# A change to a kernel

A Trainium2 kernel in Tile. Each change is traced through the code before it is run; then its result is given, and at the end why.

## The inputs

From the reference program:

~~~python
D_MODEL = 1024
BATCH = 1
SEQ = 512
DEPTH = 2
CHUNK = 64
N_MIXERS = 2
HEAD_SIZE = 64
N_HEADS = D_MODEL // HEAD_SIZE
D_FF = 4 * D_MODEL
CONV_WIDTH = 3
D_DECAY_LORA = 64
D_AAA_LORA = 64
D_MV_LORA = 32
D_GATE_LORA = 160
N_CONV_LAYERS = (DEPTH + 1) // 2
N_RWKV_LAYERS = DEPTH // 2
N_VRES = max(N_RWKV_LAYERS - 1, 0)
N_MOD = 6
NORM_EPS = 1e-6
GN_EPS = 64e-5
N_A_LAYERS = DEPTH // 2
N_B_LAYERS = DEPTH - N_A_LAYERS
GDN_HEADS = 8
GDN_DK = 128
GDN_DV = 128
GDN_KDIM = GDN_HEADS * GDN_DK
GDN_VDIM = GDN_HEADS * GDN_DV
QKV_DIM = 2 * GDN_KDIM + GDN_VDIM
GDN_PROJ_DIM = QKV_DIM + GDN_VDIM + 2 * GDN_HEADS
CONV_WIDTH_2 = 4
SB_HEADS = 8
SB_DH = D_MODEL // SB_HEADS
SB_DIM = SB_HEADS * SB_DH
Q_BLOCK = 128
D_FF_2 = -(-8 * D_MODEL // (3 * 256)) * 256
EPS = 1e-6
_drawn_inputs = setup_inputs
def setup_inputs(seed=0):
    out = dict(first_inputs(seed))
    for name, value in second_inputs(seed + 1).items():
        if name != "x":
            out[name + "_2"] = value
    return out
def setup_inputs(seed=0):
    import zlib
    import numpy as np
    out = dict(_drawn_inputs(seed))
    spreads = {}
    factors = {'rw_w1': 8.0,
     'rw_w2': 8.0,
     'rw_a0': 7.363,
     'rw_a1': 7.137,
     'rw_a2': 7.176,
     'rw_k_k': 2.97,
     'rw_ln_w': 7.011,
     'rw_ln_b': 8.0,
     'attn_norm_2': 5.245,
     'ffn_norm_2': 5.213,
     'gdn_o_gain_2': 8.0,
     'kv_norm_2': 24.507,
     'k_gain_2': 24.186,
     'sb_q_gain_2': 23.656}
    for name, (base, spread) in spreads.items():
        noise = np.random.default_rng([zlib.crc32(name.encode()), seed]).standard_normal(out[name].shape)
        drawn = base * np.exp(spread * noise) if base else spread * noise
        out[name] = __import__('jax').numpy.asarray(drawn.astype(out[name].dtype))
    for name, factor in factors.items():
        out[name] = (out[name] * factor).astype(out[name].dtype)
    return out
~~~

## The kernel

This version passes the check below. Parts that the changes do not touch are left out, as marked.

~~~python
from contextlib import ExitStack
import numpy as np
import concourse.bass as bass
import concourse.tile as tile
from concourse import mybir
from concourse._compat import with_exitstack
F32 = mybir.dt.float32
F32R = mybir.dt.float32r
AF = mybir.ActivationFunctionType
ALU = mybir.AluOpType
P = 128
S = 512
D = 1024
KD = 8
# ... lines 15 to 17 left out
def _vec_names():
# ... lines 19 to 23 left out
    for i in range(2):
        for j in range(6):
            names.append(f"ada_b{i}{j}")
# ... lines 27 to 31 left out
    names.append("cc")
    return names
VEC = {n: i * KD for i, n in enumerate(_vec_names())}
NVEC = len(VEC) * KD
VEC_OG = NVEC
VEC_KG = NVEC + 1
VEC_QG = NVEC + 2
NVEC += 3
CST = {}
# ... lines 41 to 48 stand in the diff
NCST = _c
def _consts():
    c = np.zeros((P, NCST), np.float32)
    i = np.arange(P)
    def put(n, a):
        o, w = CST[n]
        c[:, o:o + w] = a
    blk = (i[:, None] // 64) == (i[None, :] // 64)
    put("ident", np.eye(P))
    put("bd1", blk)
# ... lines 59 to 78 stand in the diff
    kt = k // P
    return np.ascontiguousarray(w.reshape(kt, P, m // bc, bc).transpose(2, 1, 0, 3)).reshape(m // bc, P, kt * bc)
def _cols(*ws, width=P):
    n = ws[0].shape[1] // width
    return np.concatenate([w[:, j * width:(j + 1) * width] for j in range(n) for w in ws], axis=1)
def _feat(v):
    return np.asarray(v).reshape(KD, P).T
def layout(I):
    I = {k: np.asarray(v) for k, v in I.items()}
    A = {}
    A["x"] = np.ascontiguousarray(I["x"][0].T.reshape(KD, P, S).transpose(1, 0, 2))
    vec = np.zeros((P, NVEC), np.float32)
    def put(n, v):
        vec[:, VEC[n]:VEC[n] + KD] = _feat(v)
    for i in range(2):
        for j in range(2):
            put(f"norm_g{i}{j}", I["norm_g"][i, j])
# ... lines 96 to 158 left out
NRAW = 4
NSPL = 2
PSB = {"mm": 2, "pA": 2, "pB": 2, "pC": 1, "pO": 1}
class Ctx:
    pass
class Kern:
    def __init__(self, ctx, tc, A, out):
        self.ctx, self.tc, self.nc, self.A, self.out = ctx, tc, tc.nc, A, out
        self.const = ctx.enter_context(tc.tile_pool(name="const", bufs=1))
        self.wp = ctx.enter_context(tc.tile_pool(name="wp", bufs=3))
        self.pp = ctx.enter_context(tc.tile_pool(name="pp", bufs=1, space=bass.MemoryType.PSUM))
# ... lines 170 to 183 left out
    def C(self, n):
        if n in self.fill:
            return self.fill[n][:, :]
        o, w = CST[n]
        return self.cst[:, o:o + w]
    def V(self, n, k=None):
        o = VEC[n]
        return self.vec[:, o:o + KD] if k is None else self.vec[:, o + k:o + k + 1]
    def phase(self, name):
        st = ExitStack()
        self.tmp = st.enter_context(self.tc.tile_pool(name="t" + name, bufs=2))
        return st
    def t(self, pool, tag, shape=(P, S), dt=F32, bufs=None):
        if tag in ("c0", "c1", "c2"):
            bufs = 1
        return pool.tile(list(shape), dt, tag=tag, name=tag, bufs=bufs)
    def ps(self, tag):
        return self.pp.tile([P, S], F32, tag=tag, name=tag, bufs=PSB[tag])
    def psa(self, tag="pA"):
        return self.ps("pA")
    def psm(self):
        return self.ps("mm")
    def wstream(self, src, kt=KD):
        nc = self.nc
        for ap in src:
            raw = self.t(self.wp, "raw", (P, KD, P), F32, NRAW)
            rv = raw[:, :kt, :]
            nc.sync.dma_start(rv, ap.rearrange("p (k c) -> p k c", k=kt))
            yield self.wsplit(rv, kt)
# ... lines 213 to 217 left out
    def mm(self, w, ahi, alo, ps=None, kt=KD, start=True, stop=True, msz=P):
# ... lines 219 to 231 left out
        ps = [self.psm(), self.psm()]
# ... lines 233 to 241 left out
        for _ in range(n - 2):
            yield self.mm(next(ws), ahi, alo)
    def pmul(self, out, a, b, op=ALU.mult):
        self.nc.gpsimd.tensor_tensor(out, a, b, op)
# ... lines 246 to 272 left out
        ps = self.psa("adaps")
        for q in range(2):
            nc.tensor.matmul(ps[:, q:q + 1], acc[:, q * P:(q + 1) * P], self.C("one"), start=True, stop=True)
# ... lines 276 to 278 left out
        for _ in range(n):
# ... lines 280 to 290 left out
    def rstd(self, ps, eps, out=None, scale=-0.5, tag="t1"):
        nc = self.nc
        l = self.t(self.tmp, tag)
        nc.scalar.activation(l, ps, AF.Ln, bias=self.C(eps))
        r = out if out is not None else self.t(self.tmp, "t2" if tag == "t1" else "c2")
        nc.scalar.activation(r, l, AF.Exp, scale=scale)
# ... lines 297 to 300 left out
        nc.scalar.activation(t, r, AF.Square, scale=float(np.sqrt(0.5)))
        nc.vector.scalar_tensor_tensor(t, ps, eps, t, ALU.add, ALU.mult)
        nc.vector.scalar_tensor_tensor(r, t, 1.5, r, ALU.subtract, ALU.mult, reverse0=True)
        return r
    def norm_rstd(self, out=None):
        ps = self.psa("normps")
        self.nc.tensor.matmul(ps, self.C("onesD"), self.ss, start=True, stop=True)
        return self.rstd(ps, "eps6", out)
    def modulated(self, pool, i, j, tag, keep=None):
        nc = self.nc
        r = self.norm_rstd()
        sh, sc = self.mod[i][3 * j], self.mod[i][3 * j + 1]
        G = self.t(self.tmp, "G", (P, KD))
# ... lines 314 to 330 left out
    def add_x(self, ps, m, gate=None, last=None):
# ... lines 332 to 338 left out
    def conv_mixer(self):
        nc, A = self.nc, self.A
        with self.phase("cv"), self.tc.tile_pool(name="cv", bufs=1) as pool:
# ... lines 342 to 344 left out
            U = [pool.tile([P, S + 2], F32, name=f"cu{i}") for i in range(2)]
# ... lines 346 to 374 left out
        ws = self.tiles(self.wstream([self.A[name][b] for b in range(8)]), 8, yh, yl)
# ... lines 376 to 378 left out
    def out_proj2(self, name, pool, tag, Y, gate=None):
        src = self.A[name]
# ... lines 381 to 387 left out
        raw = self.t(self.wp, "raw", (P, KD, P), F32, NRAW)
# ... lines 389 to 394 left out
    def mlp(self, i):
        nc, A = self.nc, self.A
        with self.phase("mlp"), self.tc.tile_pool(name="mlp", bufs=1) as pool:
# ... lines 398 to 411 left out
            def down(q, g):
                ws = self.wstream([A["mw2"][(i * 4 + q) * 8 + b] for b in range(8)])
                for m in range(KD):
                    ps = self.mm(next(ws), *g)
# ... lines 416 to 422 left out
                prev = cur
            down(3, prev)
    def table(self, after=None, name="natural_log_exp_and_others"):
        if after is None:
            self.nc.scalar.preload_act_table_set(name)
# ... lines 428 to 487 stand in the diff
                self.rwkv_proj(pool, scr, mr, nrm)
            yk = outer.enter_context(tc.tile_pool(name="ry", bufs=1))
            Y = [self.t(yk, f"y{k}") for k in range(KD)]
            with self.phase("rb"), tc.tile_pool(name="rb", bufs=1) as pool:
                self.table(self.last_act)
                omk = self.t(pool, "omk", (P, KD))
                nc.vector.tensor_scalar(omk, self.V("k_a"), -1.0, 1.0, ALU.mult, ALU.add)
# ... lines 495 to 508 stand in the diff
    def rwkv_proj(self, pool, scr, mr, nrm):
        nc, A = self.nc, self.A
        tt, stt, ts = nc.vector.tensor_tensor, nc.vector.scalar_tensor_tensor, nc.vector.tensor_scalar
        act = nc.scalar.activation
        def T(tag, shape=(P, S), bufs=1):
            return self.t(pool, tag, shape, F32, bufs)
        rr = self.norm_rstd()
        sh, scl = self.mod[1][0], self.mod[1][1]
        G = self.t(self.tmp, "G", (P, KD))
        stt(G, scl, 1.0, self.V("norm_g10"), ALU.add, ALU.mult)
# ... lines 519 to 521 left out
        def mixk(j, k, hi, lo):
            t = self.t(self.tmp, "t3")
            stt(t, xx[k], self.V(f"mu{j}", k), h[k][:, 1:], ALU.mult, ALU.add)
# ... lines 525 to 535 left out
        def lora(j, c0, ns, ps, start=True, stop=True):
            w = []
            for n in ns:
                raw = self.t(self.wp, "raw", (P, KD, P), F32, NRAW)[:, :, :n]
# ... lines 540 to 566 left out
        def w2(m, c0):
            raw = self.t(self.wp, "raw", (P, KD, P), F32, NRAW).rearrange("p k c -> p (k c)")[:, :256]
# ... lines 569 to 593 left out
        ws = self.tiles(self.wstream(wk), 8, *mr)
        for m in range(2):
            kout(m, next(ws))
        pw = self.ps("pB")
        lora(1, 0, (P,), (pw,), stop=False)
        kout(2, next(ws))
        lora(4, P, (P,), (pw,), start=False)
        kout(3, next(ws))
        Tw, Ta = small(AF.Tanh, pw[0:64, :]), small(AF.Copy, pw[64:P, :])
        pg, pg2 = self.ps("pB"), self.ps("pC")
# ... lines 604 to 616 left out
        for m in range(5, 8):
            lora2(2 * m - 10)
            lora2(2 * m - 9)
            kout(m, next(ws))
        lora2(6)
        lora2(7)
        with ExitStack() as es:
            for i in sig:
                es.enter_context(self.tc.issue_after(i.ins))
            self.last_act = act(nrm[:, :, :], nrm[:, :, :], AF.Sqrt)
        nc.vector.reciprocal(nrm[:, :, :], nrm[:, :, :])
        ws = self.tiles(self.wstream(wv), 8, *mv)
        mix(0, mr)
        for m in range(KD):
            t = self.t(self.tmp, "t2")
# ... lines 632 to 655 stand in the diff
            for k in range(KD):
                if k == 4 and m < KD - 1:
                    wq.append(next(ws))
                for j, (a, b) in enumerate(((hi, mr[0]), (hi, mr[1]), (lo, mr[0]))):
# ... lines 660 to 671 stand in the diff
            nc.scalar.copy(v3(nb), nrm[:, m, :][:, :, None].to_broadcast([P, 8, 64]))
            cs = T("cs", (P, 8, 65))
            nc.vector.tensor_tensor_scan(f2(cs), f2(one65), f2(lw), 0.0, ALU.mult, ALU.add)
            mid = T("mid", (P, 8))
            nc.vector.tensor_copy(mid, cs[:, :, 32])
            yield
            pn = self.psa()
            for c in range(4):
                nc.tensor.transpose(pn[:, c * P:(c + 1) * P], nb[:, c * P:(c + 1) * P], self.C("ident"))
            yield
# ... lines 682 to 712 stand in the diff
            yield
# ... lines 714 to 842 stand in the diff
            act(sq, yps, AF.Square)
            yield
            yield
            yield
            pv = self.psm()
            mmul(pv, self.C("bdm"), sq, start=True, stop=True)
            yield
            rr = self.rstd(pv, "epsg", tag="c1")
            yield
            yield
            yc = self.t(self.tmp, "c0")
            tt(yc, yps, rr, ALU.mult)
            act(yc, yc, AF.Identity, bias=self.V("ln_b", m), scale=self.V("ln_w", m))
            yield
            yield
            self.pmul(yc, yc, bov, ALU.add)
            yield
            yield
            self.pmul(Y[m], g, yc)
        tc = self.tc
        seen = len(nc.cur_bb.bb.instructions)
# ... lines 864 to 900 stand in the diff
                    p = last.get(i.engine)
                    if p is not None:
# ... lines 903 to 908 stand in the diff
                                                                   space=bass.MemoryType.DRAM) as dp:
            rb = self.t(pool, "rfin")
            self.norm_rstd(rb)
            fa = self.t(pool, "fa", (P, KD))
            nc.vector.tensor_tensor(fa, self.V("final_g"), self.V("attn_norm0"), ALU.mult)
            ah, al = self.gained(pool, lambda k: fa[:, k:k + 1], "a")
            for k in range(KD):
                nc.vector.scalar_tensor_tensor(self.x[k], self.x[k], self.V("final_g", k), rb, ALU.mult, ALU.mult)
                self.sumsq(k, k == 0)
            r12 = self.t(pool, "r12")
            self.norm_rstd(r12)
            nc.vector.tensor_tensor(r12, r12, rb, ALU.mult)
# ... lines 921 to 928 left out
            pt = self.psa("gt")
            for c in range(4):
                nc.tensor.matmul(pt[:, c * 16:(c + 1) * 16], ab[:, c * P:(c + 1) * P], self.C("ident")[:16, :16],
                                 start=True, stop=True)
            nat = self.t(pool, "gnat", (P, 4, 16))
            nc.scalar.copy(nat, pt[:, :64].rearrange("p (c h) -> p c h", c=4))
            beta = self.t(pool, "beta", (P, 4, 8))
            self.sigmoid(beta, nat[:, :, 0:8])
            hd = self.t(pool, "hd", (P, 16))
# ... lines 938 to 944 left out
            pt = self.psa("gt")
            gf = g.rearrange("p c h -> p (c h)")
            nc.tensor.matmul(pt[:, 0:32], self.C("tri_incl"), gf, start=True, stop=True)
            nc.tensor.matmul(pt[:, 32:64], self.C("ones1"), gf, start=True, stop=True)
            ngc = self.t(pool, "ngc", (P, 4, 8))
            gc = pt[:, 0:32].rearrange("p (c h) -> p c h", c=4)
            nc.scalar.activation(ngc, gc, AF.Copy, scale=-1.0)
            kdc = self.t(pool, "kdc", (P, 4, 8))
            nc.vector.tensor_tensor(kdc, pt[:, 32:64].rearrange("p (c h) -> p c h", c=4), ngc, ALU.add)
            nc.scalar.activation(kdc, kdc, AF.Exp)
            pr = self.psa("gr")
            for c in range(4):
                nc.tensor.matmul(pr[0:8, c * P:(c + 1) * P], g[:, c, :], self.C("tri_incl"), start=True, stop=True)
            gcr = self.t(pool, "gcr", (8, S))
            nc.scalar.copy(gcr, pr[0:8, :])
            ber = self.t(pool, "ber", (8, S))
            self.sigmoid(ber, ab[0:8, :])
            rows = dp.tile([2, 8, S], F32, name="rows")
            nc.sync.dma_start(rows[0], gcr)
# ... lines 964 to 969 stand in the diff
            pads = {t: [self.t(pool, f"pad{t}{i}", (P, S + 3)) for i in range(1)] for t in "qkv"}
            for t in "qkv":
# ... lines 972 to 978 stand in the diff
        e = self.t(pool, tag, shape)
        nc.scalar.activation(e, z, AF.Abs)
        nc.scalar.activation(e, e, AF.Exp, scale=-1.0)
        nc.scalar.activation(e, e, AF.Ln, bias=self.C("one"))
        nc.vector.scalar_tensor_tensor(out, z, 0.0, e, ALU.max, ALU.add)
        return e
    def sigmoid(self, e, c, eng=None):
        nc = self.nc
        n = e.shape[0]
        (eng or nc.gpsimd).tensor_scalar(e, c, -40.0, None, ALU.max)
        nc.scalar.activation(e, e, AF.Exp, scale=-1.0)
        nc.scalar.activation(e, e, AF.Ln, bias=self.C("one")[:n])
        nc.scalar.activation(e, e, AF.Exp, scale=-1.0)
    def silu(self, pool, c):
# ... lines 993 to 999 stand in the diff
            return self.t(pool, tag, shape, F32, bufs)
        def v3(a):
            return a.rearrange("p (c t) -> p c t", c=4)
        gcb, beb = T("gcb"), T("beb")
        nc.sync.dma_start(gcb, rows[0, hd:hd + 1, :].to_broadcast([P, S]))
        nc.sync.dma_start(beb, rows[1, hd:hd + 1, :].to_broadcast([P, S]))
        egb = T("egb", bufs=2)
        nc.scalar.activation(egb, gcb, AF.Exp)
        tt(v3(gcb), v3(gcb), self.C("addm")[:, None, :].to_broadcast([P, 4, P]), ALU.add)
        Dm = T("Dm")
        for c in range(4):
            nc.scalar.activation(Dm[:, c * P:(c + 1) * P], gcb[:, c * P:(c + 1) * P], AF.Exp,
                                 bias=ngc[:, c, hd:hd + 1])
        s = {}
        for t in "qkv":
            ps = self.mm(next(ws), ah, al)
# ... lines 1016 to 1023 left out
            if t != "v":
# ... lines 1025 to 1028 left out
                rr = self.rstd(pn, "eps6")
                stt(c, c, 128.0 ** -0.5 if t == "q" else 1.0, rr, ALU.mult, ALU.mult)
        ps = self.mm(next(ws), ah, al)
# ... lines 1032 to 1037 left out
        LT, At = T("LT"), T("At", bufs=2)
        pk, pq = self.psa("pk"), self.psa("pq")
        for c in range(4):
            sl = slice(c * P, (c + 1) * P)
            nc.tensor.matmul(pk[:, sl], k[:, sl], kb[:, sl], start=True, stop=True)
            nc.tensor.matmul(pq[:, sl], k[:, sl], q[:, sl], start=True, stop=True)
        tt(At, pq, Dm, ALU.mult)
        tt(v3(Dm), v3(Dm), self.C("strict")[:, None, :].to_broadcast([P, 4, P]), ALU.mult)
        stt(LT, pk, -1.0, Dm, ALU.mult, ALU.mult)
        pk, pv = self.psa("pkt"), self.psa("pvt")
        kd, bv = T("kd", bufs=2), T("bv", bufs=2)
        for c in range(4):
            sl = slice(c * P, (c + 1) * P)
            nc.tensor.transpose(pk[:, sl], k[:, sl], self.C("ident"))
            nc.tensor.transpose(pv[:, sl], v[:, sl], self.C("ident"))
        for c in range(4):
            sl = slice(c * P, (c + 1) * P)
            nc.scalar.activation(kd[:, sl], pk[:, sl], AF.Copy, scale=kdc[:, c, hd:hd + 1])
            nc.scalar.activation(bv[:, sl], pv[:, sl], AF.Copy, scale=beta[:, c, hd:hd + 1])
# ... lines 1057 to 1070 stand in the diff
            sl = slice(c * P, (c + 1) * P)
            pp = self.ps("pC")
            pr, pu, pS = pp[:, 0:P], pp[:, P:2 * P], pp[:, 2 * P:3 * P]
            if c > 0:
                nc.tensor.matmul(pr, ke[:, sl], Sst, start=True, stop=True)
                rhs = T("rhs", (P, P), 2)
                tt(rhs, bv[:, sl], pr, ALU.subtract)
            else:
                rhs = bv[:, sl]
            nc.tensor.matmul(pu, XT[:, c], rhs, start=True, stop=True)
            U = T("U", (P, P), 2)
            nc.scalar.copy(U, pu)
            if c < 3:
                nc.tensor.matmul(pS, kd[:, sl], U, start=True, stop=True)
                Sn = T("S", (P, P), 2)
# ... lines 1086 to 1100 left out
        rr = self.rstd(pn, "eps6", tag="c1")
        tt(o, o, rr, ALU.mult)
        stt(o, o, self.vec[:, VEC_OG:VEC_OG + 1], z, ALU.mult, ALU.mult)
    def ffn(self, i, last=False):
        nc, A = self.nc, self.A
        with self.phase("ffn"), self.tc.tile_pool(name="ffn", bufs=1) as pool:
            rb = self.t(pool, "rb")
            ah, al = self.gained(pool, lambda k: self.V(f"ffn_norm{i}", k), "a")
            self.norm_rstd(rb)
            ws = self.tiles(self.wstream([A["fgu"][i * 44 + b] for b in range(44)]), 44, ah, al)
            def up(n):
                hh, hl = self.acts(pool, "g", bufs=2)
                for m in range(n):
                    pg, pu = next(ws), next(ws)
# ... lines 1115 to 1126 left out
            def down(q, g):
                n = FCH[q][1]
                o = offs[i * 3 + q]
                src = A["fdn"][o:o + n * P * D].rearrange("(b p c) -> b p c", b=8, p=P)
# ... lines 1131 to 1144 left out
    def sb(self):
        nc, A, tc = self.nc, self.A, self.tc
        with self.phase("sb"), tc.tile_pool(name="sb", bufs=1) as pool:
# ... lines 1148 to 1156 left out
            O = [self.t(pool, f"o{k}") for k in range(KD)]
# ... lines 1158 to 1161 left out
    def sb_head(self, pool, h, ws, ka, qa, rb, qg, O):
        nc = self.nc
        tt, stt = nc.vector.tensor_tensor, nc.vector.scalar_tensor_tensor
        def T(tag, shape=(P, S), bufs=1):
            return self.t(pool, tag, shape, F32, bufs)
        def normed(ps, tag, gain):
# ... lines 1168 to 1173 left out
            rr = self.refine(self.rstd(pn, "eps6"), pn, 1e-6)
            stt(a, a, gain, rr, ALU.mult, ALU.mult)
            return a
        R = self.t
        k = normed(self.mm(next(ws), *ka), "sk", self.vec[:, VEC_KG:VEC_KG + 1])
        ps = self.mm(next(ws), *ka)
# ... lines 1180 to 1185 left out
            nc.tensor.transpose(pv[:, sl], v[:, sl], self.C("ident"))
# ... lines 1187 to 1195 left out
            pz = self.ps("pB")
# ... lines 1197 to 1230 left out
        on = (lambda n: phases is None or n in phases)
# ... lines 1232 to 1288 left out
~~~

## The check

Each version is built for the chip and then run in the instruction-level simulator with its race detector on. The run must end, and the outputs must be finite and agree with the reference within bounds. A version can fail by a data race, a semaphore race, a deadlock, NaN or inf, wrong values, a read of memory that it has not written, or a refusal by the build. The simulator fills memory that was never written with NaN and refuses most reads of bytes that still belong to an earlier tile. Tile gives a tile its slot at its first write; tiles of one tag take their slots in the order in which the code first writes them, while other ready work may be reordered; a deadlock over slots is found when the kernel is built.

## Change 1, to the kernel above

~~~diff
--- before.py
+++ after.py
@@ -41,8 +41,8 @@
 _c = 0
 for _n, _w in (
     ("ident", 128), ("bd1", 128), ("hsel", 2), ("bdc", 128), ("bdm", 128),
-    ("strict_bd", 128), ("incl_st", 64), ("addm", 128), ("strict", 128), ("tri_incl", 128), ("suffix", 128),
-    ("lv2", 128), ("lv4", 128), ("lv8", 128), ("lv16", 128), ("lv32", 128), ("id64", 64), ("lc1", 64),
+    ("ms", 128), ("addm", 128), ("strict", 128), ("tri_incl", 128), ("suffix", 128),
+    ("lv16", 64), ("lv32", 64),
     ):
     CST[_n] = (_c, _w)
     _c += _w
@@ -59,20 +59,15 @@
     put("hsel", blk[:, ::64])
     put("bdc", np.eye(P) - blk / 64.0)
     put("bdm", blk / 64.0)
-    put("strict_bd", blk & (i[:, None] < i[None, :]))
-    put("incl_st", (i[:, None] % 64) <= i[None, :64])
+    put("ms", np.concatenate([(i[:, None] % 64) < i[None, :64], (i[:, None] % 64) <= i[None, :64]], axis=1))
     put("addm", np.where(i[None, :] >= i[:, None], 0.0, NEG))
     put("strict", i[:, None] < i[None, :])
     put("tri_incl", i[:, None] <= i[None, :])
     put("suffix", i[:, None] > i[None, :])
-    for b in (1, 2, 4, 8, 16, 32):
-        same = (i[:, None] // (2 * b)) == (i[None, :] // (2 * b))
-        m = same & ((i[:, None] // b) % 2 == 1) & ((i[None, :] // b) % 2 == 0)
-        if b > 1:
-            put(f"lv{b}", m)
-        else:
-            put("lc1", m.T[:, :64] + m.T[:, 64:])
-    put("id64", np.eye(P)[:, :64] + np.eye(P)[:, 64:])
+    j = i[:64]
+    for b in (16, 32):
+        m = (j[:, None] // (2 * b) == j[None, :] // (2 * b)) & ((j[:, None] // b) % 2 == 1) & ((j[None, :] // b) % 2 == 0)
+        put(f"lv{b}", np.concatenate([m, m]))
     return c
 def _blocks(w, bc=P):
     k, m = w.shape
@@ -428,60 +423,96 @@
         else:
             with self.tc.issue_after(after.ins):
                 self.nc.scalar.preload_act_table_set(name)
-    def inv_steps(self, pool, L1, LT, LB, n, XF, top, bufs=2):
-        nc = self.nc
-        tt = nc.vector.tensor_tensor
-        X = self.t(pool, "ivX", (P, n, 64), bufs=bufs)
-        XT = self.t(pool, "ivXT", (P, n, 64), bufs=bufs)
+    def inv_scratch(self, dp, n, bufs=2):
+        nc = self.nc
+        sc = []
+        z = self.t(self.wp, "raw", (P, KD, P), F32, NRAW).rearrange("p k c -> p (k c)")[:64, :65]
+        nc.gpsimd.memset(z, 0.0)
+        for i in range(bufs):
+            d1 = dp.tile([n * 65 * 64], F32, name=f"ivd{i}")
+            d2 = dp.tile([n * 65 * 64], F32, name=f"ive{i}")
+            nc.sync.dma_start(d2[:].rearrange("(n p c) -> p n c", n=n, p=64), z[:, None, :].to_broadcast([64, n, 65]))
+            sc.append((d1, d2))
+        return sc
+    def inv_blocks(self, pool, sc, LT, n):
+        nc = self.nc
+        d1, d2 = sc
+        nm = 4 * n
+        def diag(d):
+            return d[:].rearrange("(u z) -> u z", z=1040)[:, 0:1024].rearrange("u (r k) -> u r k", k=64)[:, :, 0:16]
+        def full(d):
+            return d[:].rearrange("(c z) -> c z", z=65 * 64)[:, 0:4096].rearrange("c (p k) -> p c k", k=64)
+        two = isinstance(LT, list)
+        for i, L in enumerate(LT if two else [LT]):
+            nc.sync.dma_start(full(d1)[:, 4 * i:4 * i + 4] if two else full(d1), L)
+        M = self.t(pool, "ivM", (nm, 16, 16))
+        nc.sync.dma_start(M, diag(d1))
+        X16 = self.t(pool, "ivX16", (nm, 16, 16))
+        T16 = self.t(pool, "ivT16", (nm, 16, 16))
+        yield None
+        nc.gpsimd.memset(X16, 0.0)
+        nc.gpsimd.memset(X16.rearrange("p i j -> p (i j)")[:, 0:256:17], 1.0)
+        for j in range(15):
+            k = 15 - j
+            self.pmul(T16[:, :k, :j + 1], M[:, j, j + 1:][:, :, None].to_broadcast([nm, k, j + 1]),
+                      X16[:, j, :j + 1][:, None, :].to_broadcast([nm, k, j + 1]))
+            self.pmul(X16[:, j + 1:, :j + 1], X16[:, j + 1:, :j + 1], T16[:, :k, :j + 1], ALU.add)
+            yield None
+        nc.sync.dma_start(diag(d2), X16)
+        X = self.t(pool, "ivX", (P, 4, 64) if two else (64, n, 64))
+        if two:
+            for i in range(2):
+                nc.sync.dma_start(X[64 * i:64 * i + 64], full(d2)[:, 4 * i:4 * i + 4])
+        else:
+            nc.sync.dma_start(X, full(d2))
+        yield X
+    def inv128(self, pool, sc, LT, XF):
+        nc = self.nc
+        tt, mmul = nc.vector.tensor_tensor, nc.tensor.matmul
+        LO, HI = slice(0, 64), slice(64, P)
+        X = None
+        for X in self.inv_blocks(pool, sc, [LT[r, :, r] for r in (LO, HI)], 8):
+            pass
+        XT = self.t(pool, "ivXT", (P, 4, 64))
         def flip(o, i):
             nc.vector.transpose(o.rearrange("p n c -> p (n c)"), i.rearrange("p n c -> p (n c)"))
-        def halves(ps):
-            v = ps.rearrange("p (e n c) -> p e n c", e=2, n=n)
+        def bank():
+            v = self.ps("pB").rearrange("p (e n c) -> p e n c", e=2, n=4)
             return v[:, 0], v[:, 1]
-        self.pmul(XT, L1, self.C("id64")[:, None, :].to_broadcast([P, n, 64]), ALU.add)
-        flip(X, XT)
-        yield
-        yield
-        b = 2
-        while b <= 32:
-            pt, p2 = halves(self.ps("pB"))
-            msk = self.C(f"lv{b}").rearrange("p (h c) -> p h c", h=2)[:, None, :, :].to_broadcast([P, n, 2, 64])
-            T = self.t(pool, "ivT", (P, n, 2, 64))
-            for q in range(n):
-                nc.tensor.matmul(pt[:, q], LB[:, q], X[:, q], start=True, stop=True)
-            yield
-            tt(T, pt[:, :, None, :].to_broadcast([P, n, 2, 64]), msk, ALU.mult)
-            yield
-            for q in range(n):
-                nc.tensor.matmul(p2[:, q], T[:, q].rearrange("p h c -> p (h c)"), XT[:, q], start=True, stop=True)
-            yield
-            if b == 32 and top == 64:
-                p1, pe = halves(self.ps("pB"))
-                for q in range(n):
-                    nc.tensor.matmul(p1[0:64, q], XT[0:64, q], T[0:64, q, 0, :], start=True, stop=True)
-                tt(X[0:64], X[0:64], p1[0:64], ALU.add)
-            if b < 32:
+        flip(XT, X)
+        for b in (16, 32):
+            pt, p2 = bank()
+            for r in (LO, HI):
+                for q in range(4):
+                    mmul(pt[r, q], LT[r, q, r], X[r, q], start=True, stop=True)
+            Tm = self.t(pool, "ivT", (P, 4, 64))
+            tt(Tm, pt, self.C(f"lv{b}")[:, None, :].to_broadcast([P, 4, 64]), ALU.mult)
+            for r in (LO, HI):
+                for q in range(4):
+                    mmul(p2[r, q], Tm[r, q], XT[r, q], start=True, stop=True)
+            if b == 16:
                 tt(XT, XT, p2, ALU.add)
                 flip(X, XT)
             else:
-                for h in range(2):
-                    pr = slice(64 * h, 64 * h + 64)
-                    tt(XF[pr, :, pr], XT[pr], p2[pr], ALU.add)
-            yield
-            b *= 2
-        if top == 64:
-            for q in range(n):
-                nc.tensor.matmul(p1[64:P, q], LT[0:64, q, 64:P], X[0:64, q], start=True, stop=True)
-            nc.scalar.copy(X[64:P], p1[64:P])
-            for q in range(n):
-                nc.tensor.matmul(pe[0:64, q], X[64:P, q], XF[64:P, q, 64:P], start=True, stop=True)
-            nc.scalar.copy(XF[0:64, :, 64:P], pe[0:64])
+                p1, pe = bank()
+                for q in range(4):
+                    mmul(p1[LO, q], XT[LO, q], Tm[LO, q], start=True, stop=True)
+                tt(X[LO], X[LO], p1[LO], ALU.add)
+                for r in (HI, LO):
+                    tt(XF[r, :, r], XT[r], p2[r], ALU.add)
+        for q in range(4):
+            mmul(p1[HI, q], LT[LO, q, HI], X[LO, q], start=True, stop=True)
+        nc.scalar.copy(X[HI], p1[HI])
+        for q in range(4):
+            mmul(pe[LO, q], X[HI, q], XF[HI, q, HI], start=True, stop=True)
+        nc.scalar.copy(XF[LO, :, HI], pe[LO])
     def rwkv(self):
         nc, A, tc = self.nc, self.A, self.tc
         with ExitStack() as outer:
             dp = outer.enter_context(tc.tile_pool(name="rd", bufs=1, space=bass.MemoryType.DRAM))
             scr = {n: [dp.tile([P, S], F32, name=f"s{n}{m}") for m in range(KD)] for n in "kvwag"}
             keep = outer.enter_context(tc.tile_pool(name="rk", bufs=1))
+            sc = self.inv_scratch(dp, 8)
             nrm = self.t(keep, "nrm", (P, KD, 8))
             mr = self.acts(keep, "mr")
             with self.phase("ra"), tc.tile_pool(name="ra", bufs=1) as pool:
@@ -495,14 +526,7 @@
                 one65 = self.t(pool, "one65", (P, 8, 65))
                 nc.gpsimd.memset(one65, 1.0)
                 nc.gpsimd.memset(one65[:, :, 0:1], 0.0)
-                bds, q = {}, 0
-                for n in ("A", "B", "K", "V", "NB", "NK", "X", "S", "U"):
-                    bds[n] = [self.t(pool, f"bd{n}{i}", (P, 1 if n in "SU" else 4, 2, 64))
-                              for i in range(1 if n in "BK" else 2)]
-                    for z in bds[n]:
-                        (nc.vector if q % 2 else nc.gpsimd).memset(z, 0.0)
-                        q += 1
-                self.wkv(pool, self.wstream([A["rkv"][b] for b in range(8)]), mr, scr, bds, nrm, omk, one65, Y)
+                self.wkv(pool, self.wstream([A["rkv"][b] for b in range(8)]), mr, scr, sc, nrm, omk, one65, Y)
                 self.sqtag = "c0"
                 self.out_proj2("rwo", keep, "mr", Y, self.mod[1][2])
                 self.sqtag = "t0"
@@ -632,24 +656,22 @@
             nc.scalar.copy(t, next(ws))
             nc.sync.dma_start(scr["v"][m], t)
             gate2(m)
-    def wkv(self, pool, ws, mr, scr, bds, nrm, omk, one65, Y):
+    def wkv(self, pool, ws, mr, scr, sc, nrm, omk, one65, Y):
         nc = self.nc
         tt, stt, ts = nc.vector.tensor_tensor, nc.vector.scalar_tensor_tensor, nc.vector.tensor_scalar
         act, mmul = nc.scalar.activation, nc.tensor.matmul
         DEC = float(np.exp(-0.5))
         pr, un, wq = {}, {}, [next(ws)]
+        LO, HI = slice(0, 64), slice(64, P)
+        half = (LO, HI)
         def T(tag, shape=(P, S), bufs=1):
             return self.t(pool, tag, shape, F32, bufs)
         def v3(t):
             return t.rearrange("p (c t) -> p c t", c=8)
         def f2(t):
             return t.rearrange("p c t -> p (c t)")
-        def diag(u, n, src):
-            z = bds[n][u % len(bds[n])]
-            for h in range(2):
-                p = slice(64 * h, 64 * h + 64)
-                (nc.scalar.copy if h else nc.vector.tensor_copy)(z[p, :, h, :], src[p])
-            return z.rearrange("p c h t -> p c (h t)")
+        def hc(t):
+            return t.rearrange("p (n c) -> p n c", c=64)
         def proj(m):
             hi, lo = wq.pop()
             ps = pr[m, "r"] = self.psm()
@@ -660,12 +682,14 @@
                     mmul(ps, a[:, k, :], b[k], start=k == 0 and j == 0, stop=k == KD - 1 and j == 2)
                     yield
         def factors(m):
-            k, a, v = T("ldk"), T("lda", bufs=2), T("ldv", bufs=2)
+            k, a, v = T("ldk"), T("lda"), T("ldv", bufs=2)
             lw = T("ldw", (P, 8, 65))
             nc.gpsimd.memset(lw[:, :, 0:1], 0.0)
             nc.sync.dma_start(lw[:, :, 1:65], v3(scr["w"][m][:]))
             for t, n in ((k, "k"), (a, "a"), (v, "v")):
                 nc.sync.dma_start(t, scr[n][m])
+            yield
+            yield
             yield
             yield
             nb = T("nb")
@@ -682,31 +706,34 @@
             self.pmul(cs, cs, mid[:, :, None].to_broadcast([P, 8, 65]), ALU.subtract)
             kk = nb
             stt(kk, k, self.V("k_k", m), pn, ALU.mult, ALU.mult)
-            k2 = T("k2", bufs=2)
+            k2 = T("k2")
             act(k2, a, AF.Identity, scale=self.V("k_a", m), bias=omk[:, m:m + 1])
             yield
             yield
             self.pmul(k2, k2, k)
-            fc = T("fc", (P, 8), 2)
+            fc, fe = T("fc", (P, 8)), T("fe", (64, 2, 8), 3)
             tt(fc[:, 0:7], cs[:, 0:7, 64], cs[:, 1:8, 0], ALU.subtract)
             ep = lw
             act(ep, cs, AF.Exp, scale=-DEC)
             yield
             yield
             em = cs[:, :, 1:65]
-            act(fc[:, 0:7], fc[:, 0:7], AF.Exp, scale=-DEC)
             act(em, em, AF.Exp, scale=DEC)
+            for h in range(2):
+                act(fe[:, h, 0:7], fc[half[h], 0:7], AF.Exp, scale=-DEC)
             self.pmul(a, kk, a)
-            ar = T("ar", (P, 8, 2, 64), 2)
+            ar, bk = T("ar", (P, 8, 2, 64), 2), T("bk", (P, 8, 2, 64), 2)
             stt(ar[:, :, 0, :], v3(kk), -1.0, ep[:, :, 0:64], ALU.mult, ALU.mult)
             yield
             yield
-            self.pmul(v3(a), v3(a), em)
-            r = T("rr")
+            self.pmul(bk[:, :, 0, :], v3(a), em)
+            yield
+            yield
+            r = nb
             nc.scalar.copy(r, pr.pop((m, "r")))
-            yield
-            yield
+            self.pmul(bk[:, :, 1, :], v3(k2), em)
             tt(ar[:, :, 1, :], v3(r), ep[:, :, 1:65], ALU.mult)
+            pr[m] = bk, v, ar, fe
             yield
             yield
             stt(r, r, self.V("r_k", m), k2, ALU.mult, ALU.mult)
@@ -714,129 +741,139 @@
             pb = self.psa("pb")
             mmul(pb, self.C("bd1"), r, start=True, stop=True)
             yield
-            self.pmul(v3(k2), v3(k2), em)
-            bov = T("bov", bufs=2)
+            bov = pr[m, "o"] = T("bov", bufs=3)
             tt(bov, pb, v, ALU.mult)
-            pr[m] = a, k2, v, ar, fc, bov
-            yield
-            yield
-            yield from gram(2 * m, a, k2, ar)
-            for _ in range(8):
-                yield
-            yield from gram(2 * m + 1, a, k2, ar)
-        def gram(u, a, k2, ar):
-            c4 = slice(4 * (u % 2), 4 * (u % 2) + 4)
-            sbd4 = self.C("strict_bd").rearrange("p (h t) -> p h t", h=2)[:, None, :, :].to_broadcast([P, 4, 2, 64])
-            inc4 = self.C("incl_st")[:, None, :].to_broadcast([P, 4, 64])
-            LT, MakT = T("LT", (P, 4, P), 2), T("MakT", (P, 4, P), 3)
-            MrbT, MrkT = T("MrbT", (P, 4, 64), 3), T("MrkT", (P, 4, 64), 3)
-            L1 = T("L1", (P, 4, 64), 2)
-            for n, src, dA, dR in (("B", a, LT, MrbT), ("K", k2, MakT, MrkT)):
-                z = diag(u, n, v3(src)[:, c4, :])
-                yield
-                pg = self.psa("pg")
+            yield
+        def gram(u):
+            bk, ar = pr[u // 2][0], pr[u // 2][2]
+            c0 = 4 * (u % 2)
+            LB, G = T("LB", (64, 8, 2, 64), 3), T("G", (P, 8, 2, 64), 3)
+            un[u] = LB, G
+            pg = [None, None]
+            yield
+            for h in range(3):
+                if h < 2:
+                    pg[h] = self.psa("pg")
+                    for c in range(4):
+                        mmul(pg[h][:, c * P:(c + 1) * P], bk[half[h], c0 + c].rearrange("p a t -> p (a t)"),
+                             ar[half[h], c0 + c].rearrange("p a t -> p (a t)"), start=True, stop=True)
+                yield
+                if h < 2:
+                    ms = self.C("ms")[:, None, :].to_broadcast([P, 4, P])
+                    for o, r in ((LB, LO), (G, HI)):
+                        tt(o[r, 4 * h:4 * h + 4].rearrange("p c a t -> p c (a t)"),
+                           pg[h][r].rearrange("p (c x) -> p c x", c=4), ms[r], ALU.mult)
+                yield
+        def blocks(u):
+            un[u, "q"] = self.inv_blocks(pool, sc[u % 2], un[u][0][:, :, 0, :], 8)
+            for X in un[u, "q"]:
+                if X is not None:
+                    un[u, "X"] = X
+                yield
+        def inverse(u):
+            LB, X = un[u][0], un[u, "X"]
+            XT, XF = T("ivXT", (64, 8, 64)), T("XF", (64, 8, 64), 2)
+            un[u, "XF"] = XF
+            nc.vector.transpose(f2(XT), f2(X))
+            yield
+            yield
+            for b in (16, 32):
+                pt = hc(self.ps("pB"))
+                for q in range(8):
+                    mmul(pt[LO, q], LB[:, q, 0, :], X[:, q], start=True, stop=True)
+                yield
+                Tm = T("ivT", (64, 8, 64))
+                tt(Tm, pt[LO], self.C(f"lv{b}")[LO, None, :].to_broadcast([64, 8, 64]), ALU.mult)
+                yield
+                p2 = hc(self.ps("pB"))
+                for q in range(8):
+                    mmul(p2[LO, q], Tm[:, q], XT[:, q], start=True, stop=True)
+                yield
+                if b == 16:
+                    tt(XT, XT, p2[LO], ALU.add)
+                    nc.vector.transpose(f2(X), f2(XT))
+                else:
+                    tt(XF, XT, p2[LO], ALU.add)
+                yield
+        def copies(u):
+            bk, v, ar = pr[u // 2][:3]
+            G = un[u][1]
+            c0 = 4 * (u % 2)
+            for h in range(2):
+                nc.scalar.copy(G[LO, 4 * h:4 * h + 4], ar[half[h], c0:c0 + 4])
+                yield
+                yield
+            NN = un[u, "N"] = T("NN", (P, 8, 64), 2)
+            UV, SV = un[u, "UV"], un[u, "SV"] = T("UV", (P, 8, 64), 2), T("SV", (P, 8, 64), 2)
+            yield
+            pt = hc(self.psa("pt"))
+            for h in range(2):
                 for c in range(4):
-                    mmul(pg[:, c * P:(c + 1) * P], z[:, c], ar[:, c4][:, c].rearrange("p a t -> p (a t)"),
+                    nc.tensor.transpose(pt[:, 4 * h + c], bk[half[h], c0 + c].rearrange("p a t -> p (a t)"),
+                                        self.C("ident")[half[h], half[h]])
+            yield
+            nc.scalar.copy(NN, pt)
+            yield
+            pt = hc(self.psa("pt"))
+            for h in range(2):
+                for c in range(4):
+                    mmul(pt[HI, 4 * h + c], v3(v)[half[h], c0 + c], self.C("bdc")[half[h], half[h]],
                          start=True, stop=True)
-                yield
-                p4 = pg.rearrange("p (c a t) -> p c a t", c=4, a=2)
-                if n == "B":
-                    tt(L1, p4[:, :, 0, :], self.C("lc1")[:, None, :].to_broadcast([P, 4, 64]), ALU.mult)
-                tt(dA.rearrange("p c (h t) -> p c h t", h=2), p4[:, :, 0:1, :].to_broadcast([P, 4, 2, 64]), sbd4,
-                   ALU.mult)
-                tt(dR, p4[:, :, 1, :], inc4, ALU.mult)
-                yield
-                yield
-            un[u] = LT, L1, MakT, MrbT, MrkT
-        def inverse(u):
-            LT, L1 = un[u][:2]
-            XF = bds["X"][u % 2].rearrange("p c h t -> p c (h t)")
-            yield from self.inv_steps(pool, L1, LT, LT, 4, XF, 32, 1)
-        def copies(u):
-            a, k2, v, ar = pr[u // 2][:4]
-            un[u, "A"] = diag(u, "A", ar[:, 4 * (u % 2):4 * (u % 2) + 4, 0, :])
-            V = un[u, "V"] = T("V", (P, 4, 64), 2)
-            yield
-            for src, n in ((a, "NB"), (k2, "NK"), (v, "V")):
-                pt = self.psa("pt")
-                z = bds[n][u % 2]
-                for c in range(2):
-                    o, i = pt[:, c * P:(c + 1) * P], src[:, (2 * (u % 2) + c) * P:(2 * (u % 2) + c + 1) * P]
-                    if n == "V":
-                        mmul(o, i, self.C("bdc"), start=True, stop=True)
-                    else:
-                        nc.tensor.transpose(o, i, self.C("ident"))
-                yield
-                p4 = pt[:, 0:256].rearrange("p (c h f) -> p c h f", c=2, h=2)
-                for e in range(2):
-                    for h in range(2):
-                        p, pe = slice(64 * h, 64 * h + 64), p4[64 * e:64 * e + 64, :, h, :]
-                        nc.scalar.copy(z[p, e::2, h, :], pe)
-                        if n == "V":
-                            nc.scalar.copy(V[p, e::2, :], pe)
-                yield
-                yield
-                yield
+            yield
+            nc.scalar.copy(UV[HI], pt[HI])
+            yield
+            yield
+            nc.scalar.copy(SV[HI], pt[HI])
+            yield
         def chain(u):
-            MakT, MrbT, MrkT = un[u][2:]
-            ar, fc = pr[u // 2][3:5]
-            V, A = un[u, "V"], un[u, "A"]
-            XF, VB, NB, NK = (bds[n][u % 2].rearrange("p c h t -> p c (h t)") for n in ("X", "V", "NB", "NK"))
+            LB, G = un[u]
+            NN, UV, SV, XF = un[u, "N"], un[u, "UV"], un[u, "SV"], un[u, "XF"]
+            fe = pr[u // 2][3]
             if u % 2 == 0:
                 pr["y", u // 2] = self.ps("pO")
-                pr["S"] = None
             yps = pr["y", u // 2]
             late = []
             for c in range(4):
                 cg = 4 * (u % 2) + c
                 pp = self.ps("pC")
-                pr1, pu, pS = pp[:, 0:64], pp[:, 64:P], pp[:, P:P + 64]
-                if cg > 0:
-                    S0, S0b = pr["S"]
-                    mmul(pr1, A[:, c], S0, start=True, stop=False)
-                mmul(pr1, MakT[:, c], V[:, c], start=cg == 0, stop=True)
-                yield
-                rhs = T("rhs", (P, 64), 2)
+                pr1, pu, pS = (hc(pp[LO, i * P:(i + 1) * P]) for i in range(3))
+                K = slice(0, P) if cg else HI
+                for h in range(2):
+                    mmul(pr1[:, h], G[K, 4 * h + c, 0, :], SV[K, 4 * h + c, :], start=True, stop=True)
+                yield
+                rhs = T("rhs", (64, 2, 64), 2)
                 nc.scalar.copy(rhs, pr1)
                 yield
-                mmul(pu, XF[:, c], rhs, start=True, stop=True)
-                yield
-                U, Ub = T("U", (P, 64), 2), bds["U"][cg % 2][:, 0]
-                nc.vector.tensor_copy(U, pu)
                 for h in range(2):
-                    nc.scalar.copy(Ub[64 * h:64 * h + 64, h], pu[64 * h:64 * h + 64])
-                f = fc[:, cg:cg + 1]
-                if 0 < cg < 7:
-                    Sf = T("Sf", (P, 64))
-                    act(Sf, S0, AF.Copy, scale=f)
+                    mmul(pu[:, h], XF[:, 4 * h + c], rhs[:, h], start=True, stop=True)
+                yield
+                nc.vector.tensor_copy(UV[LO, c::4, :], pu)
                 yield
                 if cg < 7:
-                    mmul(pS, NK[:, c], V[:, c], start=True, stop=False)
-                    mmul(pS, NB[:, c], U, start=False, stop=True)
-                def out(c=c, cg=cg, Ub=Ub, S0b=S0b if cg else None):
-                    yo = yps[:, cg * 64:(cg + 1) * 64]
-                    mmul(yo, VB[:, c], MrkT[:, c], start=True, stop=False)
-                    if cg > 0:
-                        mmul(yo, S0b, ar[:, cg, 1, :], start=False, stop=False)
-                    mmul(yo, Ub.rearrange("p h t -> p (h t)"), MrbT[:, c], start=False, stop=True)
+                    for h in range(2):
+                        mmul(pS[:, h], NN[:, 4 * h + c], UV[:, 4 * h + c], start=True, stop=True)
+                def out(c=c, cg=cg, K=K):
+                    for h in range(2):
+                        yo = yps[half[h], cg * 64:(cg + 1) * 64]
+                        mmul(yo, SV[K, 4 * h + c, :], G[K, 4 * h + c, 1, :], start=True, stop=False)
+                        mmul(yo, UV[LO, 4 * h + c, :], LB[:, 4 * h + c, 1, :], start=False, stop=True)
                 late.append(out)
                 if cg > 0:
                     while late:
                         late.pop(0)()
                 yield
                 if cg < 7:
-                    Sn = T("S", (P, 64), 2)
+                    f = fe[:, :, cg:cg + 1].to_broadcast([64, 2, 64])
+                    Sn = SV[LO, c + 1::4, :] if c < 3 else un[u + 1, "SV"][LO, 0::4, :]
                     if cg > 0:
-                        stt(Sn, pS, f, Sf, ALU.mult, ALU.add)
+                        Sa = T("Sa", (64, 2, 64))
+                        tt(Sa, pS, SV[LO, c::4, :], ALU.add)
+                        tt(Sn, Sa, f, ALU.mult)
                     else:
-                        ts(Sn, pS, f, None, ALU.mult)
-                    Snb = bds["S"][cg % 2][:, 0]
-                    for h in range(2):
-                        nc.scalar.copy(Snb[64 * h:64 * h + 64, h], Sn[64 * h:64 * h + 64])
-                    pr["S"] = Sn, Snb.rearrange("p h t -> p (h t)")
+                        tt(Sn, pS, f, ALU.mult)
                 yield
         def norm(m):
-            yps, bov = pr["y", m], pr[m][5]
+            yps, bov = pr["y", m], pr[m, "o"]
             g = T("ldg")
             nc.sync.dma_start(g, scr["g"][m])
             sq = self.t(self.tmp, "c1")
@@ -864,37 +901,34 @@
         last = {}
         engines = (nc.tensor.engine, nc.vector.engine, nc.scalar.engine, nc.gpsimd.engine)
         nosync = mybir.DependencyInfo(mybir.DependencyClass.NoSync, mybir.DependencyReason.DATA)
-        def step(g):
-            if g is None:
-                return None
-            return g if next(g, self) is not self else None
-        NU = 2 * KD
         W = 12
-        G = C = K = I = R = N = None
-        projs = [proj(m) for m in range(KD)]
-        for s in range(-2 * W - 5 - 24, NU * W + 8):
-            u, o = s // W, s % W
-            if o == 0:
-                C = chain(u) if 0 <= u < NU else None
-                K = copies(u + 1) if 0 <= u + 1 < NU else None
-                I = inverse(u + 1) if 0 <= u + 1 < NU else None
-                if u % 2 == 0 and u >= 2:
-                    N = norm(u // 2 - 1)
-            if (s + 29) % 24 == 0 and 0 <= (s + 29) // 24 < KD:
-                G = factors((s + 29) // 24)
-            I = step(I)
-            C = step(C)
-            N = step(N)
-            G = step(G)
-            K = step(K)
-            I = step(I)
-            C = step(C)
-            K = step(K)
-            N = step(N)
-            G = step(G)
-            if (s + 49) % 24 == 0 and 0 <= (s + 49) // 24 < KD:
-                R = projs[(s + 49) // 24]
-            R = step(R)
+        plan = {}
+        def at(slot, kind, g):
+            plan.setdefault(slot, []).append((kind, g))
+        for u in range(2 * KD):
+            at(W * u, "C", chain(u))
+            at(W * u - 7, "I", inverse(u))
+            at(W * u - 11, "K", copies(u))
+            at(W * u - 26, "G", gram(u))
+            at(W * u - 23, "Q", blocks(u))
+        for m in range(KD):
+            at(2 * W * m - 37, "F", factors(m))
+            at(2 * W * m - 55, "R", proj(m))
+            at(2 * W * (m + 1), "N", norm(m))
+        live = []
+        def step(kinds, n=1):
+            for kind in kinds:
+                for e in [e for e in live if e[0] == kind]:
+                    for _ in range(n):
+                        if next(e[1], self) is self:
+                            live.remove(e)
+                            break
+        for s in range(min(plan), 2 * KD * W + 10):
+            live.extend(plan.get(s, []))
+            step("IC")
+            step("NGFKIC")
+            step("Q", 3)
+            step("KNGFR")
             ins = nc.cur_bb.bb.instructions
             for i in ins[seen:]:
                 if i.engine in engines:
@@ -903,6 +937,7 @@
                         tc.add_manual_dep(i, p, nosync, reason="slot order")
                     last[i.engine] = i.name
             seen = len(ins)
+        assert not live
     def gdn(self):
         nc, A, tc = self.nc, self.A, self.tc
         with self.phase("gd"), tc.tile_pool(name="gd", bufs=1) as pool, tc.tile_pool(name="gdd", bufs=1,
@@ -964,6 +999,7 @@
             nc.sync.dma_start(rows[1], ber)
             O = [self.t(pool, f"o{k}") for k in range(KD)]
             ws = self.wstream([A["gin"][b] for b in range(32)])
+            sc = self.inv_scratch(dp, 8)
             xf = [self.t(pool, f"xf{i}", (P, 4, P)) for i in range(2)]
             for z in xf:
                 nc.gpsimd.memset(z, 0.0)
@@ -972,7 +1008,7 @@
                 for pdt in pads[t]:
                     nc.gpsimd.memset(pdt[:, 0:3], 0.0)
             for hd_ in range(8):
-                self.gdn_head(pool, hd_, ws, ah, al, r12, pads, rows, xf[hd_ % 2], beta, ngc, kdc, O)
+                self.gdn_head(pool, hd_, ws, ah, al, r12, pads, rows, sc[hd_ % 2], xf[hd_ % 2], beta, ngc, kdc, O)
             self.out_proj2("gout", pool, "a", O)
     def softplus(self, out, z, pool, tag, shape, zlin=None):
         nc = self.nc
@@ -993,7 +1029,7 @@
         e = self.t(self.tmp, "t2")
         self.sigmoid(e, c)
         self.nc.vector.tensor_tensor(c, c, e, ALU.mult)
-    def gdn_head(self, pool, hd, ws, ah, al, r12, pads, rows, XT, beta, ngc, kdc, O):
+    def gdn_head(self, pool, hd, ws, ah, al, r12, pads, rows, sc, XT, beta, ngc, kdc, O):
         nc = self.nc
         tt, stt, ts = nc.vector.tensor_tensor, nc.vector.scalar_tensor_tensor, nc.vector.tensor_scalar
         def T(tag, shape=(P, S), bufs=1):
@@ -1057,14 +1093,7 @@
         tt(q, q, egb, ALU.mult)
         ke = T("ke", bufs=2)
         tt(ke, kb, egb, ALU.mult)
-        LB = T("LB", (P, 4, P))
-        self.pmul(LB, v3(LT), self.C("bd1")[:, None, :].to_broadcast([P, 4, P]))
-        L1 = T("L1", (P, 4, 64))
-        for h in range(2):
-            pr = slice(64 * h, 64 * h + 64)
-            tt(L1[pr], v3(LT)[pr, :, pr], self.C("lc1")[pr, None, :].to_broadcast([64, 4, 64]), ALU.mult)
-        for _ in self.inv_steps(pool, L1, v3(LT), LB, 4, XT, 64):
-            pass
+        self.inv128(pool, sc, v3(LT), XT)
         po = self.ps("pO")
         Sst = None
         for c in range(4):
~~~

### Trace

1. The diff, hunk by hunk.
 - Constants: `strict_bd`, `incl_st`, `lv2`..`lv8`, `id64`, `lc1` go; `ms` (128 columns) arrives; `lv16` and `lv32` narrow to 64 columns.
 - `inv_steps` becomes `inv_scratch`, `inv_blocks` and `inv128`: DRAM tiles `ivd`/`ive`, SBUF tags `ivM`, `ivX16`, `ivT16`, `ivX`, `ivXT`, `ivT`, PSUM tag `pB`.
 - `rwkv` drops `bds` and passes `sc`.
 - `factors` packs `bk` and `ar` (P,8,2,64) and adds `fe`; `a` and `k2` drop to one slot, `bov` rises to three, `r` reuses `nb`.
 - `gram`, `blocks`, `inverse`, `copies` and `chain` use `LB`, `G`, `NN`, `UV`, `SV`, `XF`, `Sa`.
 - The scheduler becomes `plan`/`live`. GDN calls `inv128`.

2. DRAM indexing. Each scratch holds 8·65·64 = 33280 elements, so `diag` has 33280/1040 = 32 = `nm` rows. Block u = 4c+b starts at 4160c + 1040b, and 1040 = 16·64 + 16: row 16b, column 16b of matrix c. The last element of b=3 is 3120 + 15·64 + 15 = 4095, inside the 4096 that `full` writes per matrix. So `diag(d1)` never reads the 64-element gap.

3. Does `full(d2)` read unwritten DRAM outside the diagonal blocks? The DMA from `z` covers `(n p c)` with 8·64·65 = 33280 elements, all of d2, after `nc.gpsimd.memset(z, 0.0)`. Later users rewrite only the diagonal blocks. That closes it.

4. Substitution. `M[:, j, i]` holds LT[j,i] = L[i,j]. For j=0: k=15, `T16[:, :15, :1]` is the product, and rows 1..15 of X16 take it. For j=7: k=8, widths 8. For j=14: k=1, width 15. Row j is final before it is used, giving (I−L)⁻¹ for each 16-block. The diagonal view `0:256:17` has 16 elements. The GpSimd operands are all SBUF.

5. Merging. `pt = LT.T @ X` is LX; the mask keeps the lower-left block; `p2 = Tm.T @ XT` is (X·Tm)ᵀ. The Trainium skill's VectorE page says DVE transposes independent 32×32 blocks. Could the flips lose a block? The first flip sees 16-blocks, the second 32-blocks after b=16; both lie on the 32-diagonal. After b=32 nothing is flipped, and `p1` forms X[LO] directly. In `inv128`, `p1[HI]` is L21·X11 and `pe` is its transpose times X22ᵀ, which lands in `XF[LO, :, HI]`. Algebra holds.

6. Packed RWKV algebra. Rows LO of `pg` are b against (a, r); rows HI are k2 against them. `ms` gives strict for columns 0..63 and inclusive for 64..127, so LB holds LT and MrbT, and G[HI] holds MakT and MrkT. `copies` puts `ar` in G[LO]. `SV` is [S; V], so `G[K]`·`SV[K]` gives A·S + Mak·V. `NN` rows are b then k2 tokens, and `UV` is [U; V]. The old `pS*f + S0*f` equals `(pS + S)*f`.

7. Unwritten halves. At cg=0, `K = HI`, so SV[LO] is not read. At c<3, Sn goes to `SV[LO, c+1::4]`, indices c+1 and c+5. At cg=3 it goes to `un[u + 1, "SV"][LO, 0::4]`. Does that name exist? `copies(u+1)` starts at slot 12u+1, two steps a slot, and makes SV at its fifth step, slot 12u+3. Chain step 24 falls at 12u+11. `fe` is written for 0..6 and read for cg<7. Both are covered.

8. Schedule. `factors(m)` starts at 24m−37 and sets `pr[m]` at its 15th step, slot 24m−30; `gram(2m)` starts at 24m−26. `proj(m)` issues its 24th matmul at 24m−32, before `pr.pop` at 24m−30. `gram(u)` writes the last LB half at step 5, slot 12u−24; `blocks(u)` starts at 12u−23 and stores X at step 17, slot 12u−18; `inverse(u)` starts at 12u−7. `norm(7)` starts at 192, needs about 11 steps at two a slot, and the range ends at 201, so `assert not live` holds.

9. Slot deadlock on `ivX`, one slot. `blocks(u+1)` reaches step 17 at 12u−6, so its DMA into the next X is traced before `inverse(u)` reads X in the b=32 matmul (step 7, slot 12u−4). Does that matmul wait on anything behind the DMA? Its data are X (rewritten from XT), LB and pB of u; the slot-order edges hold it behind PE work traced earlier, and the new X is first used at 12u+5. SP is not in `engines`, so no slot-order edge binds it. The DMA simply waits for the release.

10. Other slots. LB(u) is last read at chain step 23, slot 12u+11 in the first `step("IC")`; LB(u+3) is first written later in that slot. `ldv` of m+2 loads at 24m+11, after `copies(2m+1)` uses v near 24m+5. `bov` of m+3 comes at 24m+44, after `norm(m)` near 24m+29. The next `yps` is first written around 24m+29, after `norm` reads the old one near 24m+27.

11. SBUF in wkv: the new tiles add about 60 KiB. Removed: `bds` 26 KiB, LT/MakT/MrbT/MrkT/L1 18 KiB, one slot each of `lda`/`k2`/`rr` 6 KiB, V and the `iv` tags 6 KiB, small ones about 1, constants 2.75. Nearly even. The whole total cannot be formed, so no refusal follows.

12. PSUM row tiles. In `copies`, `transpose(pt[:, 4 * h + c], bk[half[h], ...])` writes one bank from rows 0–63 and then rows 64–127, over all quadrants; the V matmuls do likewise. At cg=0 `yo` accumulates from HI rows and then LO rows. The Trainium skill's PSUM page says TensorE writes from different row tiles of one tiling mode into one bank × quadrant collide if simultaneous, though it also says matmuls start and complete in program order. Queue order alone orders these. `gram` uses separate banks and `inv128` separate quadrants. Whether the simulator flags the pair is not settled by a printed line; it remains the live hazard.

13. Accumulation bits: each `yo` pair is issued back to back, start then continue. A later `start=True` in the bank meets only finished groups, whose data remain. No sum is lost.

14. Weighing: algebra, first writes, slots and plan all close. The riskiest new access is the DRAM round trip through d1/d2, closed by the zero fill of d2 and by tile dependencies. The row-tile sharing in `copies` could surface as a bank conflict, but is possible rather than certain. The forecast is that the version passes, with B as the main alternative.

Verdict before the run: it passes the check (chance of passing: 69 in 100).

### Result

The version failed with a data race.

~~~text
PsumBankConflict: PSUM bank conflict (core 0): PE WRITE(pA_6220) and the earlier PE WRITE(pA_6220) both use PSUM bank 0, partitions 0-31, and nothing orders them: the earlier instruction is PE instruction #3054 and engine PE is only synchronized with PE instructions through #3042. PSUM collision: two Tensor Engine matmuls from different row tiles (stationary operands at SBUF partitions 0 and 64, tiling mode 64x128) write the same PSUM bank quadrant (partitions 0-127 and 0-127) without ordering. The PE array runs different row tiles of one tiling mode concurrently; on trn2 this is NRT error 1004 (PSUM_COLLISION) at 4 or more fp32 columns per matmul and silently wrong sums at 1-2 columns.
Prior Instruction I-6224 :  PE Matmult out=[dt.float32@pA_6220_set+192:[[512, 128], [1, 64]]] in=[dt.float32@cst_64_set:[[1282, 64], [1, 64]], dt.float32@bk_6050_set+384:[[1024, 64], [1, 128]]] start_tensor_calc=True stop_tensor_calc=True is_transpose=True tile_size=(64, 128) tile_position=(0, 0) 
Current Instruction I-6225 :  PE Matmult out=[dt.float32@pA_6220_set+256:[[512, 128], [1, 64]]] in=[dt.float32@cst_64_set+82112:[[1282, 64], [1, 64]], dt.float32@bk_6050_set+65536:[[1024, 64], [1, 128]]] start_tensor_calc=True stop_tensor_calc=True is_transpose=True tile_size=(64, 128) tile_position=(64, 0) 
~~~

## Trying a fix

Step 12 found it. In `copies`, prior I-6224 (`pA_6220` +192, position (0, 0)) is h=0, c=3; current I-6225 (+256, position (64, 0)) is h=1, c=0. Full-row operands replace both half-row loops, and a zeroed first state lets `yo` at cg=0 use all rows too.

~~~diff
--- before.py
+++ after.py
@@ -807,22 +807,26 @@
             UV, SV = un[u, "UV"], un[u, "SV"] = T("UV", (P, 8, 64), 2), T("SV", (P, 8, 64), 2)
             yield
-            pt = hc(self.psa("pt"))
+            pt = self.psa("pt")
+            for c in range(4):
+                nc.tensor.transpose(pt[:, c * P:(c + 1) * P], bk[:, c0 + c].rearrange("p a t -> p (a t)"),
+                                    self.C("ident"))
+            yield
+            p4 = pt.rearrange("p (c h f) -> p c h f", c=4, h=2)
             for h in range(2):
-                for c in range(4):
-                    nc.tensor.transpose(pt[:, 4 * h + c], bk[half[h], c0 + c].rearrange("p a t -> p (a t)"),
-                                        self.C("ident")[half[h], half[h]])
-            yield
-            nc.scalar.copy(NN, pt)
-            yield
-            pt = hc(self.psa("pt"))
+                nc.scalar.copy(NN[:, 4 * h:4 * h + 4, :], p4[:, :, h, :])
+            yield
+            pt = self.psa("pt")
+            for c in range(4):
+                mmul(pt[HI, c * P:(c + 1) * P], v3(v)[:, c0 + c], self.C("bdc"), start=True, stop=True)
+            yield
+            p4 = pt.rearrange("p (c h f) -> p c h f", c=4, h=2)
             for h in range(2):
-                for c in range(4):
-                    mmul(pt[HI, 4 * h + c], v3(v)[half[h], c0 + c], self.C("bdc")[half[h], half[h]],
-                         start=True, stop=True)
-            yield
-            nc.scalar.copy(UV[HI], pt[HI])
-            yield
-            yield
-            nc.scalar.copy(SV[HI], pt[HI])
+                nc.scalar.copy(UV[HI, 4 * h:4 * h + 4, :], p4[HI, :, h, :])
+            yield
+            yield
+            if u % 2 == 0:
+                nc.gpsimd.memset(SV[LO, 0::4, :], 0.0)
+            for h in range(2):
+                nc.scalar.copy(SV[HI, 4 * h:4 * h + 4, :], p4[HI, :, h, :])
             yield
         def chain(u):
@@ -838,5 +842,5 @@
                 pp = self.ps("pC")
                 pr1, pu, pS = (hc(pp[LO, i * P:(i + 1) * P]) for i in range(3))
-                K = slice(0, P) if cg else HI
+                K = slice(0, P)
                 for h in range(2):
                     mmul(pr1[:, h], G[K, 4 * h + c, 0, :], SV[K, 4 * h + c, :], start=True, stop=True)
~~~

Each transpose now covers both heads over 128 rows; block-diagonal `bdc` keeps the V product per head. The memset supplies the zero state before cg=0, so `SV` and `G` are read whole and written. No tile, slot or yield is added. Only narrower copies and one memset per even unit are new. The first error came early, so a later row-tile pair, the DRAM round trip or GDN values may still fail, but passing is likelier. Chance of passing: 74 in 100.

The patched version passed the check.

The run confirms that the patched version passes the whole check; it was not run on a chip. The patch cures the collision because the stationary and moving operands of each changed write group now all start at partition 0; it adds no wait between those writes. It gives up the half-row operands in `copies` and at `cg` 0. No run tested the `yo` hunk alone. The forecast's "Only narrower copies and one memset per even unit are new" is false: at `cg` 0, `pr1` and `yo` now also read rows 0–63 of `G` and `SV`.

## Why change 1 failed

The deciding rule, in the message and on the Trainium skill's PSUM page, is that different row tiles of one tiling mode must not write one bank quadrant unordered; software has to order them. The outputs are 64 columns wide, and the page measured error 1004 at 4 or more, so that error is to be expected on a chip. The old kernel transposed full 128-partition inputs in `copies`, which is one row tile.

The trace in hindsight. Step 12 found the pair, cited the collision rule, and then let it go: "Whether the simulator flags the pair is not settled by a printed line". It set program-order completion against a rule that names TensorE against TensorE and leaves synchronization to software. The printed loops show no wait between `h` 0 and `h` 1, and Tile gives two TensorE writes to one bank of one tile queue order only, so the pair was certain to be unordered; step 14 still ranked it as possible and named the DRAM round trip riskiest.

The `yo` site at `cg` 0, also in step 12, is a second fault by the same rule. The first run stopped before it could show there, and the patched version removes it.

Two smaller slips in step 12: the V matmuls wrote only `pt[HI]`, not all quadrants; and `inv128` is not protected by separate quadrants alone. `p1[LO]` and `pe[LO]` share a bank quadrant from row tiles 0 and 64, ordered through `nc.scalar.copy(X[HI], p1[HI])`.

To carry over. When a change splits matmuls or transposes into operands of fewer than 128 rows, list for each PSUM bank quadrant the operands' row tiles; two different row tiles of one tiling mode with nothing but the PE queue order between them are a collision hazard.
